# A change to a kernel

A Trainium2 kernel in Tile. Each change is traced through the code before it is run; then its result is given, and at the end why.

## The inputs

From the reference program:

~~~python
D_MODEL = 1024
BATCH = 1
SEQ = 256
DEPTH = 2
DIFF_QK_DIM = 64
DIFF_V_DIM = 2 * DIFF_QK_DIM
N_DIFF_HEADS = (D_MODEL // 2) // DIFF_V_DIM
DIFF_WIDTH = N_DIFF_HEADS * DIFF_V_DIM
SG_GROUP_DIM = 128
N_SG_GROUPS = (D_MODEL // 2) // SG_GROUP_DIM
SG_WIDTH = N_SG_GROUPS * SG_GROUP_DIM
MIX_WIDTH = DIFF_WIDTH + SG_WIDTH
CHUNK = 128
QK_COLS = N_DIFF_HEADS * 2 * DIFF_QK_DIM
IN_COLS = 2 * QK_COLS + DIFF_WIDTH + 2 * SG_WIDTH
ROPE_THETA = 10000.0
Q_BLOCK = 128
N_EXPERT_GROUPS = 4
EXPERTS_PER_GROUP = 8
N_EXPERTS = N_EXPERT_GROUPS * EXPERTS_PER_GROUP
TOP_K_IN_GROUP = 2
D_EXPERT = 512
DEEPNORM_ALPHA = (2.0 * DEPTH) ** 0.25
DEEPNORM_BETA = (8.0 * DEPTH) ** -0.25
LN_EPS = 1e-5
ADA_SCALE = 0.1
kernel_name = "hymba_diffattn_sgmlp_hmoe_deepnorm"
~~~

The reference program's inputs, by name, type and shape:

~~~text
x: float32 [1, 256, 1024]
c: float32 [1, 1024]
w_ada: float32 [2, 1024, 6144]
b_ada: float32 [2, 6144]
w_in: float32 [2, 1024, 2560]
lambda_q1: float32 [2, 64]
lambda_k1: float32 [2, 64]
lambda_q2: float32 [2, 64]
lambda_k2: float32 [2, 64]
subln_g: float32 [2, 128]
sg_ln_g: float32 [2, 4, 128]
sg_ln_b: float32 [2, 4, 128]
w_spatial: float32 [2, 4, 128, 128]
b_spatial: float32 [2, 4, 128]
w_out: float32 [2, 1024, 1024]
ln1_g: float32 [2, 1024]
ln1_b: float32 [2, 1024]
w_group: float32 [2, 1024, 4]
b_group: float32 [2, 4]
w_router: float32 [2, 4, 1024, 8]
b_router: float32 [2, 4, 8]
w_gate: float32 [2, 32, 1024, 512]
w_up: float32 [2, 32, 1024, 512]
w_down: float32 [2, 32, 512, 1024]
ln2_g: float32 [2, 1024]
ln2_b: float32 [2, 1024]
~~~

## The kernel

This version passes the check below. Parts that the changes do not touch are left out, as marked.

~~~python
import math
from contextlib import ExitStack
import concourse.bass as bass
import concourse.tile as tile
from concourse import mybir
from concourse._compat import with_exitstack
F32 = mybir.dt.float32
BF16 = mybir.dt.bfloat16
I32 = mybir.dt.int32
AF = mybir.ActivationFunctionType
ALU = mybir.AluOpType
AX = mybir.AxisListType
PSUM = bass.MemoryType.PSUM
P = 128
SLOTS = 64
RING = 18
FIXED = 4
WIDE = 8
EPS = 1e-5
LNEXP = "natural_log_exp_and_others"
OFF = 1024.0
@with_exitstack
def kernel_body(
    ctx: ExitStack,
    tc: tile.TileContext,
    x, c, w_ada, b_ada, w_in, lambda_q1, lambda_k1, lambda_q2, lambda_k2, subln_g,
    sg_ln_g, sg_ln_b, w_spatial, b_spatial, w_out, ln1_g, ln1_b, w_group, b_group,
    w_router, b_router, w_gate, w_up, w_down, ln2_g, ln2_b, rope_cos, rope_sin,
    out,
):
    nc = tc.nc
    V, S, G, T = nc.vector, nc.scalar, nc.gpsimd, nc.tensor
    L = w_in.shape[0]
    D = x.shape[2]
    NT = x.shape[1]
    NTC = NT // P
    KD = D // P
    DE = w_gate.shape[3]
    KF = DE // P
    NE = w_gate.shape[1]
    NG = w_group.shape[2]
    EG = NE // NG
    NR = NE - FIXED
    UNITS = [[(p0 + j, 64 * j, 64) for j in range(2)] for p0 in range(0, FIXED + WIDE, 2)]
    FOURS = [[(p0 + j, 32 * j, 32) for j in range(4)] for p0 in range(FIXED + WIDE, NE, 4)]
    UNITS += FOURS[:-2] + [FOURS[-1], FOURS[-2]]
    NU = len(UNITS)
    NQ = (NU + 1) // 2
    H = 4
    ALPHA = (2.0 * L) ** 0.25
    HALF = D // 2
    ctx.enter_context(tc.manual_schedule())
    ring = ctx.enter_context(tc.tile_pool(name="ring", bufs=1))
    const = ctx.enter_context(tc.tile_pool(name="const", bufs=1))
    small_pool = ctx.enter_context(tc.tile_pool(name="small", bufs=1))
    TWO = ("mx", "smx", "sgst", "bnst", "mv", "rs", "nm", "attss", "attrs", "adaraw",
           "rs_vln", "rs_yln", "rs_tln", "rs_vat", "rs_yat", "rs_tat")
    class small:
        @staticmethod
        def tile(shape, dt, tag, name):
            return small_pool.tile(shape, dt, tag=tag, name=name, bufs=2 if tag in TWO else 1)
    rows = ctx.enter_context(tc.tile_pool(name="rows", bufs=1))
    pa = ctx.enter_context(tc.tile_pool(name="pa", bufs=2, space=PSUM))
    py = ctx.enter_context(tc.tile_pool(name="py", bufs=4, space=PSUM))
    pm = ctx.enter_context(tc.tile_pool(name="pm", bufs=2, space=PSUM))
    stream = []
    def add(key, src):
        stream.append((key, src))
    def add_k(keys_srcs, halves=(0, 1)):
        for hf in halves:
            for key, w in keys_srcs:
                add(key + (hf,), w.rearrange("(p k) f -> p k f", k=KD)[:, 4 * hf:4 * hf + 4, :])
    ADA_COLS = {"s1": (0, 2048), "g1": (2048, 3072), "s2": (3072, 5120), "g2": (5120, 6144)}
    def add_ada(l, part, ks):
        c0, c1 = ADA_COLS[part]
        n = 2048 // (c1 - c0)
        for k in ks:
            add(("ada", l, part, k), w_ada[l].rearrange("(p k) f -> p k f", k=KD)[:, n * k:n * k + n, c0:c1])
    def add_in(l, secs):
        for s in secs:
            add_k([(("in", l, s), w_in[l][:, s * 512:(s + 1) * 512])])
    def add_out(l):
        for hf in (1, 0):
            for h in range(2):
                src = (w_out[l][hf * 512:(hf + 1) * 512, h * 512:(h + 1) * 512]
                       .rearrange("(k p) f -> p k f", p=P))
                add(("out", l, h, hf), src)
    def down_parts(i):
        if i == NU - 1:
            return [((0, 4), (0, 512)), ((0, 2), (512, 1024)), ((2, 4), (512, 1024))]
        return [((0, 2), (0, 1024)), ((2, 4), (0, 1024))]
    def add_experts(l):
        def of(w, place, k, ks, cs_=None):
            def src(e):
                v = w[l][bass.ds(e, 1)].rearrange("o (p k) f -> p (o k) f", k=k) if place >= FIXED else (
                    w[l, place].rearrange("(p k) f -> p k f", k=k))
                v = v[:, ks[0]:ks[1], :]
                return v if cs_ is None else v[:, :, cs_[0]:cs_[1]]
            return src
# ... lines 100 to 107 left out
    Q_, K_, V_, U_, VS_ = 0, 1, 2, 3, 4
# ... lines 109 to 128 left out
    slots = [ring.tile([P, 4 * 512], F32, tag=f"w{i}", name=f"w{i}") for i in range(RING)]
    free = list(range(RING))
    held, slot_of, taken = {}, {}, {}
    keys = {}
    pos = {"issued": 0, "done": 0}
    later = []
    def pump(limit=RING):
        while pos["issued"] < len(stream) and pos["issued"] - pos["done"] < limit:
            key, src = stream[pos["issued"]]
            slot_of[key] = free.pop(0)
            cond = {}
            if key[0] in ("gate", "up", "down"):
                l, place = key[1], key[2]
                if place >= FIXED and (l, place) not in taken:
                    taken[l, place] = [
                        nc.values_load(keys[l][0:1, i, place - FIXED:place - FIXED + 1],
                                       engines=[mybir.EngineType.SP], min_val=0, max_val=m)
                        for i, m in ((0, NE * NT + NE - 1), (1, NE - 1))]
                if place >= FIXED:
                    cond = {"cond": taken[l, place][0] > NE - 1}
# ... lines 149 to 156 left out
    def done(*keys):
        for key in keys:
            held.pop(key)
            free.append(slot_of.pop(key))
            pos["done"] += 1
        pump()
    class Work:
        def __init__(self, name, sizes):
            self.stack, self.sizes, self.name = ExitStack(), sizes, name
            self.pool = self.stack.enter_context(tc.tile_pool(name=name, bufs=1))
        def tile(self, shape, dt, tag, name, bufs=None):
            return self.pool.tile(shape, dt, tag=tag, name=f"{name}_{self.name}", bufs=bufs or self.sizes.get(tag, 1))
    def front_pool(l):
        return Work(f"front{l}", {"t2": 3, "aT": 2})
    def moe_pool(l):
        return Work(f"moe{l}", {"XT": 3})
    cT = const.tile([P, KD], F32, name="cT")
    nc.sync.dma_start(cT, c.rearrange("o (p k) -> (o p) k", k=KD))
    X = const.tile([P, NTC, KD, P], F32, name="X")
    fp = front_pool(0)
    xin = fp.tile([P, NTC, D], F32, tag="hT", name="xin")
    def Xn(tci, half=None):
        v = X[:, tci] if half is None else X[:, tci, :, half * 64:(half + 1) * 64]
        return v.rearrange("t k p -> t p k")
    badac = const.tile([P, L, 6, KD], F32, name="badac")
    cos = const.tile([P, NTC, 32], F32, name="cos")
    sin = const.tile([P, NTC, 32], F32, name="sin")
# ... lines 184 to 187 left out
    ident = const.tile([P, P], F32, name="ident")
# ... lines 189 to 191 left out
    identb = const.tile([P, P], BF16, name="identb")
    V.tensor_copy(identb, ident)
    maskb = const.tile([P, P], BF16, name="maskb")
# ... lines 195 to 197 left out
    onesb = const.tile([P, P], BF16, name="onesb")
    G.memset(onesb, 1.0)
    upper = const.tile([P, P], BF16, name="upper")
# ... lines 201 to 203 left out
    iota = const.tile([P, SLOTS], F32, name="iota")
    G.iota(iota, pattern=[[1, SLOTS]], base=-int(OFF), channel_multiplier=0,
           allow_small_or_imprecise_dtypes=True)
    desc = const.tile([P, 8], F32, name="desc")
    G.iota(desc, pattern=[[-1, 8]], base=8, channel_multiplier=0, allow_small_or_imprecise_dtypes=True)
    onec = const.tile([P, 1], F32, name="onec")
    G.memset(onec, 1.0)
    def dma(dst, src):
        later.append((dst, src))
    lncol = const.tile([P, 4, L, KD], F32, name="lncol")
    assert L == 2
    R_LN1G, R_LN1B, R_LN2G, R_LN2B, R_ADA, R_SG, R_BS, R_RT, NROW = 0, 2, 4, 6, 8, 12, 14, 15, 16
    rw3 = const.tile([P, D], BF16, name="rw3")
    pick3 = const.tile([P, 32], BF16, name="pick3")
    pick = fp.tile([P, 32], F32, tag="wT", name="pick")
    V.tensor_tensor(pick, ident[:, 0:32], ident[:, 64:96], op=ALU.add)
    V.tensor_tensor(pick3, pick, ident[:, 96:128], op=ALU.add)
    rws = const.tile([NROW, 1], F32, name="rws")
# ... lines 222 to 227 left out
    fold = const.tile([P, NG + NE], F32, name="fold")
    V.tensor_tensor(fold, ident[:, 0:NG + NE], ident[:, 64:64 + NG + NE], op=ALU.add)
    sublnc = const.tile([P, L], F32, name="sublnc")
    selg = const.tile([P, 2], F32, name="selg")
    for i in range(2):
        V.tensor_tensor(selg[:, i:i + 1], ident[:, 64 * i:64 * i + 1], ident[:, 64 * i + 32:64 * i + 33], op=ALU.add)
    wrs = [const.tile([P, KD, NG + NE], F32, name=f"wr{l}") for l in range(L)]
    lam = const.tile([P, L], F32, name="lam")
    stage = {}
    def lam_init(l):
        return 0.8 - 0.6 * math.exp(-0.3 * l)
    def load_spatial(l, fp):
        wsp = fp.tile([P, 4, P], F32, tag="wT", name=f"wsp{l}")
        if l == 0:
            dma(wsp, w_spatial[l].rearrange("g t s -> t g s"))
        else:
            G.dma_start(wsp, w_spatial[l].rearrange("g t s -> t g s"))
        stage["w", l] = wsp
    def spatial_T(l, fp):
        wsp = stage.pop(("w", l))
        G.affine_select(wsp, wsp, pattern=[[0, 4], [-1, P]], base=0, channel_multiplier=1,
                        compare_op=ALU.is_ge, fill=0.0)
        ps = pm.tile([P, 4, P], F32, tag="m", name=f"wTps{l}")
        for g in range(4):
            T.transpose(ps[:, g, :], wsp[:, g, :], ident)
        S.copy(wsp, ps)
        return wsp
    def setup_loads(fp):
        dma(cos, rope_cos.rearrange("(c p) f -> p c f", p=P))
        dma(sin, rope_sin.rearrange("(c p) f -> p c f", p=P))
        rw = fp.tile([NROW, D], F32, tag="zu", name="rw")
# ... lines 259 to 272 left out
        gst = fp.tile([1, 2, 2, L * 64], F32, tag="gr", name="lamst")
# ... lines 274 to 281 left out
        def reorder(l, rg, rr):
            G.tensor_copy(wrs[l][:, :, 0:NG], rg)
            G.tensor_copy(wrs[l][:, :, NG:].rearrange("p k (g e) -> p g k e", g=NG), rr)
        for l in range(L):
            st = fp.tile([P, 3 * P], F32, tag="aT", name=f"rst{l}")
# ... lines 287 to 292 left out
    def setup_compute():
        lst = stage.pop("lam")
        sm = const.tile([1, 2, L], F32, name="lamsm")
# ... lines 296 to 298 left out
        ex = const.tile([1, 2, L], F32, name="lamex")
        S.activation(ex, sm, AF.Exp)
        lr = const.tile([1, L], F32, name="lamrow")
# ... lines 302 to 305 left out
    def setup_lambda():
        lr = stage.pop("lr")
        ps = pm.tile([P, 512], F32, tag="m", name="lamps")
        T.matmul(ps[:, 0:L], onec[0:1, :].to_broadcast([1, P]), lr, start=True, stop=True)
        V.tensor_copy(lam, ps[:, 0:L])
    def scale_rows(fp):
        rw = stage["rw"]
        V.tensor_scalar_mul(rw, rw, rws)
        four = fp.tile([NROW, 4, 32], F32, tag="aT", name="four")
        V.tensor_copy(four, ident[0:NROW, 0:32].unsqueeze(1).to_broadcast([NROW, 4, 32]))
        stage["four"] = four
    def split_rows(fp):
        rw, four = stage.pop("rw"), stage.pop("four")
        for c0 in (0, 512):
            sl = slice(c0, c0 + 512)
            ps = pm.tile([P, 512], F32, tag="m", name="rwps")
# ... lines 322 to 324 left out
            r1 = fp.tile([P, 512], F32, tag="t2", name="rwr")
# ... lines 326 to 329 left out
    def spread(ps, r, c0, n, start, stop):
        T.matmul(ps, pick3[:, r:r + 1].to_broadcast([P, ps.shape[0]]), rw3[:, c0:c0 + n], start=start, stop=stop)
    csl = const.tile([P, KD], F32, name="csl")
    S.activation(csl, cT, AF.Silu)
    def cs(k):
        return csl[:, k:k + 1].to_broadcast([P, 32])
    S.preload_act_table_set(LNEXP)
    modc = const.tile([P, L, 4, KD], F32, name="modc")
    def ada_add(l, first, raw):
        src = 0 if first == 0 else 3
        V.tensor_tensor(modc[:, l, first:first + 2, :], raw, badac[:, l, src:src + 2, :], op=ALU.add)
    def ada_sum(l, part, folded, meanwhile=None):
        ps = pa.tile([P, 512], F32, tag="a", name=f"ada{l}_{part}")
# ... lines 343 to 355 left out
    def ada_cols(l, first, ps, pool):
        r = pool.tile([P, 512], F32, tag="t2", name=f"adar{l}_{first}")
        S.copy(r, ps)
        raw = small.tile([P, 2, KD], F32, tag="adaraw", name=f"adaraw{l}_{first}")
        for k0 in (0, 4):
            tp = pm.tile([64, 4, 2, 2, 32], F32, tag="m", name="adaT")
            for k in range(4):
                T.transpose(tp[:, k].rearrange("p w h c -> p (w h c)"), r[:, k0 + k::KD], ident)
            for h in range(2):
                V.tensor_copy(raw[64 * h:64 * h + 64, :, k0:k0 + 4].rearrange("p w k -> p k w"),
                              tp[:, :, :, h, 0])
        ada_add(l, first, raw)
# ... lines 368 to 393 left out
    def gate_sum(l, part, which, ps=None):
        if ps is None:
            ps = pa.tile([P, 512], F32, tag="a", name=f"gate{l}_{part}")
# ... lines 397 to 410 left out
    def gate_copy(l, which, ps, pool, tag="t2"):
        r = pool.tile([P, 512], F32, tag=tag, name=f"gr{l}_{which}")
        S.copy(r, ps)
        return r
    def gate_finish(full, r):
        for h in range(2):
            ps2 = pm.tile([P, 512], F32, tag="m", name="gtps")
            T.matmul(ps2, selg[:, h:h + 1].to_broadcast([P, P]), r, start=True, stop=True)
            S.activation(full[:, h * 512:(h + 1) * 512], ps2, AF.Identity, bias=onec)
    def rescale_step(h, r, op):
        ps = pm.tile([P, 512], F32, tag="m", name="rsps")
        spread(ps, r, h * 512, 512, True, True)
        for tci in range(NTC):
            V.tensor_tensor(Xn(tci, h), Xn(tci, h), ps.rearrange("t (p k) -> t p k", k=KD), op=op)
    def rescale(rg, rb):
        for h in range(2):
            rescale_step(h, rg, ALU.mult)
            rescale_step(h, rb, ALU.add)
    def affine_cols(l, sub):
        gc = small.tile([P, KD], F32, tag=f"gc{sub}", name=f"gc{l}_{sub}")
        bc = small.tile([P, KD], F32, tag=f"bc{sub}", name=f"bc{l}_{sub}")
        sh, sc = modc[:, l, 2 * sub, :], modc[:, l, 2 * sub + 1, :]
        V.tensor_scalar_add(gc, sc, 1.0)
        if sub == 0 and l == 0:
            V.tensor_copy(bc, sh)
            return gc, bc
        g, b = (lncol[:, 0, l], lncol[:, 1, l]) if sub else (lncol[:, 2, l - 1], lncol[:, 3, l - 1])
        V.tensor_tensor(bc, b, gc, op=ALU.mult)
        V.tensor_tensor(bc, bc, sh, op=ALU.add)
        V.tensor_tensor(gc, gc, g, op=ALU.mult)
        return gc, bc
    def rstd_of(dst, v, scale, shape, nm, meanwhile=None):
        ve = small.tile(shape, F32, tag="rs_v" + nm, name="rsv")
        V.tensor_scalar(ve, v, scale, EPS, op0=ALU.mult, op1=ALU.add)
        y = small.tile(shape, F32, tag="rs_y" + nm, name="rsy")
# ... lines 446 to 449 left out
        t = small.tile(shape, F32, tag="rs_t" + nm, name="rst")
# ... lines 451 to 460 left out
    def mean_rstd(st):
        mv = small.tile([P, 2], F32, tag="mv", name="mv")
        V.bn_aggr(mv, st)
        rs = small.tile([P, 1], F32, tag="rs", name="rs")
        rstd_of(rs, mv[:, 1:2], 1.0, [P, 1], "ln")
        return mv[:, 0:1], rs
    def normalise(tci):
        st = small.tile([P, 2, 6], F32, tag="bnst", name="bnst")
        flat = X[:, tci].rearrange("t k p -> t (k p)")
        for h in range(2):
            V.bn_stats(st[:, h, :], flat[:, h * 512:(h + 1) * 512])
        mu, rs = mean_rstd(st)
        V.tensor_scalar(flat, flat, mu, rs, op0=ALU.subtract, op1=ALU.mult)
    def normalise_psum(tci, ps, st):
        mu, rs = mean_rstd(st)
        nm = small.tile([P, 1], F32, tag="nm", name="nm")
        V.scalar_tensor_tensor(nm, mu, -1.0, rs, op0=ALU.mult, op1=ALU.mult)
        S.activation(Xn(tci, 1), ps[1].rearrange("t (p k) -> t p k", k=KD), AF.Identity, scale=rs, bias=nm)
        V.tensor_scalar(Xn(tci, 0), ps[0].rearrange("t (p k) -> t p k", k=KD), mu, rs,
                        op0=ALU.subtract, op1=ALU.mult)
    def transpose_X(pool, tag, tci, kk):
        ps = pool.tile([P, 4, P], F32, tag=tag, name="hTps")
        for k in range(4):
            T.transpose(ps[:, k, :], X[:, tci, kk + k, :], ident)
        return ps
    def make_hT(dst_k, gc, bc, tci, early=None):
        for kk in range(0, KD, 4):
            ps = early.pop((tci, kk)) if early else transpose_X(pm, "m", tci, kk)
            for i in range(4):
                k = kk + i
                dst = dst_k(k)[:, tci * P:(tci + 1) * P]
                if kk == 0:
                    V.tensor_scalar(dst, ps[:, i, :], gc[:, k:k + 1], bc[:, k:k + 1], op0=ALU.mult, op1=ALU.add)
                else:
                    S.activation(dst, ps[:, i, :], AF.Identity, scale=gc[:, k:k + 1], bias=bc[:, k:k + 1])
    def mixing(l, fp, y_prev, sts):
        hT = fp.tile([P, KD, NT], F32, tag="hT", name="hT")
        def section(l, s, tci):
            ps = pa.tile([P, 512], F32, tag="a", name=f"sec{l}_{s}_{tci}")
            for k in range(KD):
                T.matmul(ps, hT[:, k, tci * P:(tci + 1) * P], held["in", l, s, k // 4][:, k % 4, :],
                         start=(k == 0), stop=(k == KD - 1))
                if tci == NTC - 1 and k % 4 == 3:
                    done(("in", l, s, k // 4))
            return ps
        gc, bc = affine.pop(l) if l else affine_cols(l, 0)
        if l > 0:
            gsum1 = gate_sum(l, "g1", 2)
            normalise_psum(0, y_prev[0], sts[0])
        for tci in range(NTC):
            make_hT(lambda k: hT[:, k], gc, bc, tci, early)
            if tci == 0:
                if l > 0:
# ... lines 514 to 521 left out
        qk = fp.tile([P, 2, H, NT], F32, tag="qk", name="qk")
        rq = {}
        def rope(ps, which, tci):
            pv = ps.rearrange("t (m h f) -> t m h f", h=2, f=32)
            a = fp.tile([P, 8, 2, 32], F32, tag="t2", name="ropea")
            b = fp.tile([P, 8, 2, 32], F32, tag="t2", name="ropeb")
# ... lines 528 to 536 left out
        def qk_T(which, tci):
            a = rq.pop((which, tci))
            ps = pm.tile([P, H, P], F32, tag="m", name="qkTps")
            for h in range(H):
                T.transpose(ps[:, h, :], a[:, h * P:(h + 1) * P], ident)
            S.copy(qk[:, which, :, tci * P:(tci + 1) * P], ps)
        zv = fp.tile([P, NTC, 512], F32, tag="zv", name="zv")
        def vs_part(tci):
            ps = section(l, VS_, tci)
            S.activation(zv[:, tci, :], ps, AF.Gelu)
        def vs_stats():
            mv = small.tile([P, NTC, 4, 2], F32, tag="sgmv", name="sgmv")
            for tci in range(NTC):
                for g in range(4):
                    st = small.tile([P, 6], F32, tag="sgst", name="sgst")
                    V.bn_stats(st, zv[:, tci, g * P:(g + 1) * P])
                    V.bn_aggr(mv[:, tci, g, :], st)
            rs = small.tile([P, NTC, 4], F32, tag="sgrs", name="sgrs")
            rstd_of(rs.rearrange("p c g -> p (c g)"), mv[:, :, :, 1].rearrange("p c g -> p (c g)"), 1.0,
                    [P, NTC * 4], "sg")
            return mv, rs
        def vs_norm(mv, rs):
            for tci in range(NTC):
                for g in range(4):
                    z = zv[:, tci, g * P:(g + 1) * P]
                    V.tensor_scalar(z, z, mv[:, tci, g, 0:1], rs[:, tci, g:g + 1], op0=ALU.subtract, op1=ALU.mult)
            for c0, op in ((0, ALU.mult), (512, ALU.add)):
                ps = pm.tile([P, 512], F32, tag="m", name="sgps")
                spread(ps, R_SG + l, c0, 512, True, True)
                for tci in range(NTC):
                    V.tensor_tensor(zv[:, tci, :], zv[:, tci, :], ps, op=op)
        kcols = [(0, P), (P, 3 * P)]
        es = {}
        def scores(h):
            s_ps = [py.tile([P, 512], F32, tag="s", name=f"s{h}_{m}") for m in range(2)]
# ... lines 572 to 579 left out
            mx = small.tile([P, 2, 2], F32, tag="mx", name="mx")
            e = fp.tile([P, 2, 3 * P], F32, tag="t2", name=f"e{h}")
            sm = small.tile([P, 2, 2], F32, tag="smx", name="smx")
# ... lines 583 to 601 left out
        def a_T(h):
            e = es.pop(h)
            ps = pm.tile([P, 3, P], F32, tag="m", name="aTps")
            for i in range(3):
                T.transpose(ps[:, i, :], e[:, 0, i * P:(i + 1) * P], ident)
            t = fp.tile([P, 3, P], F32, tag="aT", name=f"aT{h}")
            V.tensor_copy(t, ps)
            aTs[h] = t
        def att(h):
            vh = slice(h * P, (h + 1) * P)
            t = aTs.pop(h)
            T.matmul(ovs[0][:, h, :], t[:, 0, :], vv[:, 0, vh], start=True, stop=True)
            T.matmul(ovs[1][:, h, :], t[:, 1, :], vv[:, 0, vh], start=True, stop=False)
            T.matmul(ovs[1][:, h, :], t[:, 2, :], vv[:, 1, vh], start=False, stop=True)
        def att_norm(ov, qc):
            ss = small.tile([P, H], F32, tag="attss", name="attss")
            at = fp.tile([P, H, P], F32, tag="t2", name=f"at{qc}")
            for h in range(H):
                S.activation(at[:, h, :], ov[:, h, :], AF.Square, accum_out=ss[:, h:h + 1])
            rs = small.tile([P, H], F32, tag="attrs", name="attrs")
            rstd_of(rs, ss, 1.0 / P, [P, H], "at")
            V.tensor_tensor(at, ov, rs.unsqueeze(2).to_broadcast([P, H, P]), op=ALU.mult)
            return at
        def att_T(qc, at):
            ps = pm.tile([P, H, P], F32, tag="m", name="attT")
            for h in range(H):
                T.transpose(ps[:, h, :], at[:, h, :], ident)
            V.tensor_scalar(cat[:, :, qc * P:(qc + 1) * P], ps, sublnc[:, l:l + 1], 1.0 - lam_init(l),
                            op0=ALU.mult, op1=ALU.mult)
        def spatial(wT):
            for n in range(NTC):
                ps = py.tile([P, 512], F32, tag="s", name="mix")
                spread(ps, R_BS, l * 512, 512, True, True)
                for g in range(4):
                    T.matmul(ps[:, g * P:(g + 1) * P], zv[:, n, g * P:(g + 1) * P], wT[:, g, :],
                             start=False, stop=True, skip_group_check=True)
                zn = zu[:, :, n * P:(n + 1) * P]
                V.tensor_tensor(zn, zn, ps.rearrange("c (g t) -> c g t", g=4), op=ALU.mult)
        def u_part(g):
            ps = pa.tile([P, 512], F32, tag="a", name=f"u{g}")
            for k in range(KD):
                T.matmul(ps[:, 0:NT], held["in", l, U_, k // 4][:, k % 4, g * P:(g + 1) * P], hT[:, k, :],
                         start=(k == 0), stop=(k == KD - 1))
                if g == 3 and k % 4 == 3:
                    done(("in", l, U_, k // 4))
            S.activation(zu[:, g, :], ps[:, 0:NT], AF.Gelu)
        def rescale_part(i):
            if l == 0:
                return
            h, (r, op) = i // 2, ((R_LN2G, ALU.mult), (R_LN2B, ALU.add))[i % 2]
            ps = pm.tile([P, 512], F32, tag="m", name="rsps")
            spread(ps, r + l - 1, h * 512, 512, True, True)
            row = fp.tile([P, 512], F32, tag="t2", name="rsrow")
            S.copy(row, ps)
            for tci in range(NTC):
                G.tensor_tensor(Xn(tci, h), Xn(tci, h), row.rearrange("t (p k) -> t p k", k=KD), op=op)
        folds = ada_fold(l, "s2")
        def fold_on(n):
            for _ in range(n):
                next(folds, None)
# ... lines 662 to 682 left out
        zu = fp.tile([P, 4, NT], F32, tag="zu", name="zu")
        folds_too = ada_fold_too(l + 1, "s1") if l + 1 < L else iter(())
        def fold_too(n):
            for _ in range(n):
                next(folds_too, None)
# ... lines 688 to 709 left out
        vv = fp.tile([P, NTC, 512], F32, tag="zv", name="vv")
# ... lines 711 to 718 left out
        ovs = [py.tile([P, 512], F32, tag="s", name=f"att{qc}").rearrange("t (h d) -> t h d", h=H) for qc in range(NTC)]
        cg = fp.tile([P, 2, D], F32, tag="hT", name="cg")
# ... lines 721 to 733 left out
        def wo(tci, h, hf):
            w = held["out", l, h, hf]
            if hf == 1:
                o_ps[tci].append(py.tile([P, 512], F32, tag="s", name=f"wo{tci}{h}"))
            for kk in range(4):
                T.matmul(o_ps[tci][h], (cat, zu)[hf][:, kk, tci * P:(tci + 1) * P], w[:, kk, :],
                         start=(hf == 1 and kk == 0), stop=(hf == 0 and kk == 3))
            if tci == NTC - 1:
                done(("out", l, h, hf))
# ... lines 743 to 760 left out
    def residual(tci, h, ps, gt, pool):
        t = pool.tile([P, 512], F32, tag="t2", name="res")
        V.tensor_tensor(t, ps, gt[:, h * 512:(h + 1) * 512], op=ALU.mult)
        xv = Xn(tci, h)
        V.tensor_tensor(xv, xv, t.rearrange("t (p k) -> t p k", k=KD), op=ALU.add)
    def one_hot_max(lg, shape, nm, res):
        red = shape[:-1] + [1]
        n = shape[-1]
        m = small.tile(red, F32, tag="ohm" + nm, name="ohm" + nm)
        oh = small.tile(shape, F32, tag="oh" + nm, name="oh" + nm)
        f = small.tile(red, F32, tag="ohf" + nm, name="ohf" + nm)
# ... lines 772 to 780 left out
    def routing(l, wr, asum, fp):
        Xp = fp.tile([P, KD, 3 * NTC * P // 2], F32, tag="Xp", name="Xp")
        parts = Xp.bitcast(BF16).rearrange("t k (a c d) -> t a c k d", a=3, c=NTC)
        rem = []
        lgT = fp.tile([P, NT], F32, tag="sg", name="lgT")
# ... lines 786 to 788 left out
        ada_cols(l, 2, ada_sum(l, "s2", KD // 2), fp)
        gc, bc = affine_cols(l, 1)
        S.copy(parts[:, 0, 0], X[:, 0])
        rem.append(fp.tile([P, KD, P], F32, tag="eo", name="rem0"))
        G.tensor_tensor(rem[0], X[:, 0], parts[:, 0, 0], op=ALU.subtract)
        S.copy(parts[:, 0, 1], X[:, 1])
        rem.append(fp.tile([P, KD, P], F32, tag="XT", name="rem1"))
        G.tensor_tensor(rem[1], X[:, 1], parts[:, 0, 1], op=ALU.subtract)
        hTs = [fp.tile([P, KD // 2, NT], F32, tag="XT", name=f"hT{i}") for i in range(2)]
        def hk(k):
            return hTs[k // 4][:, k % 4]
        make_hT(hk, gc, bc, 0, early)
        S.copy(parts[:, 1, 0], rem[0])
        G.tensor_tensor(parts[:, 2, 0], rem[0], parts[:, 1, 0], op=ALU.subtract)
        for kk in (0, 4):
            early[1, kk] = transpose_X(py, "s", 1, kk)
        make_hT(hk, gc, bc, 1, early)
        S.copy(parts[:, 1, 1], rem[1])
        G.tensor_tensor(parts[:, 2, 1], rem[1], parts[:, 1, 1], op=ALU.subtract)
        rem.clear()
        NL = NG + NE
        ps = pa.tile([P, 512], F32, tag="a", name="rt")
        for k in range(0, KD, 2):
            for j in range(2):
                T.matmul(ps[64 * j:64 * j + NL, 0:NT], wr[:, k + j, :], hk(k + j),
                         start=(k == 0), stop=(k == KD - 2))
        V.tensor_copy(lgT[0:NL], ps[0:NL, 0:NT])
        S.copy(lgT[64:64 + NL], ps[64:64 + NL, 0:NT])
        ps2 = pa.tile([P, 512], F32, tag="a", name="rt2")
        lgp = ps2[:, 0:NTC * NL].rearrange("p (c n) -> p c n", c=NTC)
# ... lines 819 to 821 left out
        lgbig = fp.tile([P, NTC, NL + 2 * NE], F32, tag="wt", name="lgbig")
# ... lines 823 to 831 left out
        ge = small.tile(sh3, F32, tag="ge", name="ge")
        def experts_of_groups():
            yield from one_hot_max(le, sh4, "a", ra)
            yield V.scalar_tensor_tensor(le2, ra[1], -3.0e38, le, op0=ALU.mult, op1=ALU.add)
            yield from one_hot_max(le2, sh4, "b", rb)
            yield V.tensor_tensor(both, ra[1], rb[1], op=ALU.add)
        def group():
            yield from one_hot_max(gl, sh3, "g", rg)
            yield V.tensor_tensor(ge, gl, rg[0].to_broadcast(sh3), op=ALU.subtract)
# ... lines 841 to 844 left out
        S.activation(ge, ge, AF.Exp)
        mk = small.tile(sh4, BF16, tag="mk", name="mk")
        V.tensor_tensor(mk, both, goh.unsqueeze(3).to_broadcast(sh4), op=ALU.mult)
        mkf = mk.rearrange("p c g e -> p c (g e)")
        ps3 = pa.tile([P, 512], F32, tag="a", name="rt3")
        pos_ps = ps3[:, 0:NTC * NE].rearrange("p (c e) -> p c e", e=NE)
        T.matmul(pos_ps[:, 0, :], upper, mkf[:, 0, :], start=True, stop=True)
        T.matmul(pos_ps[:, 1, :], upper, mkf[:, 1, :], start=True, stop=False)
        T.matmul(pos_ps[:, 1, :], onesb, mkf[:, 0, :], start=False, stop=True)
        cnt_ps = ps3[:, NTC * NE:NTC * NE + NE]
        T.matmul(cnt_ps, onesb, mkf[:, 0, :], start=True, stop=False)
        T.matmul(cnt_ps, onesb, mkf[:, 1, :], start=False, stop=True)
        posm = small.tile([P, NTC, NE], F32, tag="posm", name="posm")
        V.scalar_tensor_tensor(posm, mkf, -OFF, pos_ps, op0=ALU.mult, op1=ALU.add)
        def rest(pool):
            dv = small.tile([P, NTC, NG], F32, tag="dv", name="dv")
            V.tensor_tensor(dv, rb[0].rearrange("p c g o -> p c (g o)"), ra[0].rearrange("p c g o -> p c (g o)"),
                            op=ALU.subtract)
            S.activation(dv, dv, AF.Exp)
            gp = small.tile([P, NTC, 1], F32, tag="gp", name="gp")
            V.tensor_reduce(gp, ge, axis=AX.X, op=ALU.add)
            V.reciprocal(gp, gp)
            V.tensor_tensor(goh, goh, gp.to_broadcast(sh3), op=ALU.mult)
            w1 = small.tile(sh3, F32, tag="w1", name="w1")
            V.tensor_scalar_add(w1, dv, 1.0)
            V.reciprocal(w1, w1)
            V.tensor_tensor(w1, w1, goh, op=ALU.mult)
            V.tensor_tensor(dv, w1, dv, op=ALU.mult)
            comb = small.tile(sh4, F32, tag="comb", name="comb")
            V.tensor_tensor(comb, ra[1], w1.unsqueeze(3).to_broadcast(sh4), op=ALU.mult)
            V.tensor_tensor(rb[1], rb[1], dv.unsqueeze(3).to_broadcast(sh4), op=ALU.mult)
            V.tensor_tensor(comb, comb, rb[1], op=ALU.add)
            combf = comb.rearrange("p c g e -> p c (g e)")
            pc = pool.tile([P, NTC + 4, NE], F32, tag="wt", name="pc")
            V.tensor_copy(pc[:, 0:NTC + 1, :].rearrange("p c e -> p (c e)"), ps3[:, 0:(NTC + 1) * NE])
            return combf, pc
        def places(comb, pc, pool, done_):
            key, rank, more = (pc[:, NTC + 1 + i, :] for i in range(3))
            sh = [P, NR, NR]
            yield V.scalar_tensor_tensor(key, pc[:, NTC, :], float(NE), iota[:, 0:NE], op0=ALU.mult, op1=ALU.add)
            one = pool.tile(sh, BF16, tag="eo", name="one")
            kr, rr = key[:, FIXED:], rank[:, FIXED:]
            yield V.tensor_tensor(one, kr.unsqueeze(1).to_broadcast(sh), kr.unsqueeze(2).to_broadcast(sh), op=ALU.is_gt)
            yield V.tensor_reduce(rr, one, axis=AX.X, op=ALU.add)
            V.memset(more[:, 0:FIXED], 32.0)
            V.tensor_scalar(more[:, FIXED:], rr, float(WIDE), 32.0, op0=ALU.is_lt, op1=ALU.mult)
            V.tensor_scalar_add(rr, rr, -OFF)
            yield V.tensor_tensor(one, rr.unsqueeze(1).to_broadcast(sh),
                                  iota[:, 0:NR].unsqueeze(2).to_broadcast(sh), op=ALU.is_equal)
            prod = pool.tile(sh, F32, tag="XT", name="prod")
            kt = small.tile([1, 2, NR], I32, tag="cn", name="cn")
            for i, (src, dst) in enumerate(((kr, key), (iota[:, FIXED:NE], rank))):
                V.tensor_tensor(prod[0:1], one[0:1], src[0:1].unsqueeze(1).to_broadcast([1, NR, NR]), op=ALU.mult)
                V.tensor_reduce(dst[0:1, FIXED:], prod[0:1], axis=AX.X, op=ALU.add)
                yield V.tensor_scalar_add(kt[:, i, :], dst[0:1, FIXED:], OFF)
            keys[l] = kt
            V.tensor_tensor(pc[:, 0:NTC + 1, :], pc[:, 0:NTC + 1, :],
                            more.unsqueeze(1).to_broadcast([P, NTC + 1, NE]), op=ALU.subtract)
            ovc = small.tile([P, NTC, NE], F32, tag="ovc", name="ovc")
            V.scalar_tensor_tensor(ovc, pc[:, 0:NTC, :], 32.0, comb, op0=ALU.is_ge, op1=ALU.mult)
            cm = small.tile([P, 1], F32, tag="cm", name="cm")
            V.tensor_reduce(cm, pc[:, NTC, :], axis=AX.X, op=ALU.max)
            V.tensor_scalar_add(cm, cm, 32.0)
            ci = small.tile([P, 1], I32, tag="ci", name="ci")
            yield V.tensor_copy(ci, cm)
            done_["over"] = ovc, ci
            for nm, src in (("pos", posm), ("comb", comb)):
                for tci in range(NTC):
                    yield V.tensor_tensor(prod, one, src[:, tci, FIXED:].unsqueeze(1).to_broadcast(sh), op=ALU.mult)
                    yield V.tensor_reduce(src[:, tci, FIXED:], prod, axis=AX.X, op=ALU.add)
                done_[nm] = True
        hTs.clear()
        return gc, bc, Xp, posm, rest, places, gsum
    def spill(l, gc, bc, Xp, ovc, ci, gt, mp):
        n = nc.values_load(ci[0:1, 0:1], min_val=0, max_val=NT + 32)
        with tc.If(n > SLOTS):
            parts = Xp.bitcast(BF16).rearrange("t k (a c d) -> t a c k d", a=3, c=NTC)
            for k in range(KD):
                ps = pa.tile([P, 512], F32, tag="a", name="ovh")
                for tci in range(NTC):
                    for a in range(3):
                        T.matmul(ps[:, tci * P:(tci + 1) * P], parts[:, a, tci, k, :], identb,
                                 start=(a == 0), stop=(a == 2))
                S.activation(Xp[:, k, 0:NT], ps[:, 0:NT], AF.Identity, scale=gc[:, k:k + 1], bias=bc[:, k:k + 1])
            with tc.For_i(0, NE, 1) as e:
                for kk in range(KF):
                    f0 = kk * P
                    wg = mp.tile([P, KD, P], F32, tag="XT", name="ovg", bufs=3)
                    G.dma_start(wg, w_gate[l][bass.ds(e, 1), :, f0:f0 + P].rearrange(
                        "o (p k) f -> p (o k) f", k=KD))
                    wu = mp.tile([P, KD, P], F32, tag="XT", name="ovu", bufs=3)
                    G.dma_start(wu, w_up[l][bass.ds(e, 1), :, f0:f0 + P].rearrange(
                        "o (p k) f -> p (o k) f", k=KD))
                    wd = [mp.tile([P, 512], F32, tag=tag, name=f"ovd_{tag}", bufs=1) for tag in ("a", "aT")]
                    for h in range(2):
                        G.dma_start(wd[h], w_down[l][bass.ds(e, 1), f0:f0 + P, h * 512:(h + 1) * 512].rearrange(
                            "o p f -> p (o f)"))
                    gps = pa.tile([P, 512], F32, tag="a", name="ovgp")
                    ups = pa.tile([P, 512], F32, tag="a", name="ovup")
                    for ps, w in ((gps, wg), (ups, wu)):
                        for k in range(KD):
                            T.matmul(ps[:, 0:NT], w[:, k, :], Xp[:, k, 0:NT], start=(k == 0), stop=(k == KD - 1))
                    aT = mp.tile([P, NT], F32, tag="sg", name="ova", bufs=1)
                    S.activation(aT, gps[:, 0:NT], AF.Silu)
                    V.tensor_tensor(aT, aT, ups[:, 0:NT], op=ALU.mult)
                    for tci in range(NTC):
                        for h in range(2):
                            ps = pm.tile([P, 512], F32, tag="m", name="ovps")
                            T.matmul(ps, aT[:, tci * P:(tci + 1) * P], wd[h], start=True, stop=True)
                            t = mp.tile([P, 512], F32, tag="t2", name="ovt")
                            V.tensor_scalar_mul(t, ps, ovc[:, tci, bass.ds(e, 1)])
                            V.tensor_tensor(t, t, gt[:, h * 512:(h + 1) * 512], op=ALU.mult)
                            xv = Xn(tci, h)
                            V.tensor_tensor(xv, xv, t.rearrange("t (p k) -> t p k", k=KD), op=ALU.add)
    def last_rows(l, mp):
        fg = mp.tile([P, D], F32, tag="XT", name="fing", bufs=3)
        fb = mp.tile([P, D], F32, tag="Xp", name="finb")
        for row, r in ((fg, R_LN2G + l), (fb, R_LN2B + l)):
            for h in range(2):
                ps = pm.tile([P, 512], F32, tag="m", name="finps")
                spread(ps, r, h * 512, 512, True, True)
                (V.tensor_copy if h else S.copy)(row[:, h * 512:(h + 1) * 512], ps)
        return fg, fb
    def experts(l, gc, bc, Xp, posm, rest, places, gsum, mp):
        Gs, Ws, XTs = {}, {}, {}
        parts = Xp.bitcast(BF16).rearrange("t k (a c d) -> t a c k d", a=3, c=NTC)
        def selection(q):
            g = mp.tile([P, NTC, 2 * P], BF16, tag="G", name=f"G{q}")
            for u, unit in enumerate(UNITS[2 * q:2 * q + 2]):
                (p0, _, w), n = unit[0], len(unit)
                sh = [P, NTC, n, w]
                V.tensor_tensor(g[:, :, u * P:(u + 1) * P].rearrange("p c (e s) -> p c e s", s=w),
                                iota[:, 0:w].unsqueeze(1).unsqueeze(1).to_broadcast(sh),
                                posm[:, :, p0:p0 + n].unsqueeze(3).to_broadcast(sh), op=ALU.is_equal)
            Gs[q] = g
        def weights(q):
            t = mp.tile([P, NTC, 2 * P], F32, tag="W", name=f"W{q}")
            for u, unit in enumerate(UNITS[2 * q:2 * q + 2]):
                (p0, _, w), n = unit[0], len(unit)
                sh = [P, NTC, n, w]
                cols = slice(u * P, (u + 1) * P)
                V.tensor_tensor(t[:, :, cols].rearrange("p c (e s) -> p c e s", s=w),
                                Gs[q][:, :, cols].rearrange("p c (e s) -> p c e s", s=w),
                                comb[:, :, p0:p0 + n].unsqueeze(3).to_broadcast(sh), op=ALU.mult)
            Ws[q] = t
        def gather(q, js=(0, 1)):
            g = Gs[q]
            nj = len(js)
            for j in js:
                XTs[2 * q + j] = mp.tile([P, KD, P], F32, tag="XT", name=f"XT{2 * q + j}", bufs=3)
            for kk in range(0, KD, 2):
                ps = pm.tile([P, 2, 2, P], F32, tag="m", name="gps")[:, :, 0:nj, :]
                for k in (kk, kk + 1):
                    for a in range(3):
                        for tci in range(NTC):
                            T.matmul(ps[:, k - kk].rearrange("p j s -> p (j s)"), parts[:, a, tci, k, :],
                                     g[:, tci, js[0] * P:(js[-1] + 1) * P], start=(a == 0 and tci == 0), stop=(a == 2 and tci == NTC - 1))
                for k in (kk, kk + 1):
                    for i, j in enumerate(js):
                        dst = XTs[2 * q + j][:, k, :]
                        if kk % 4 == 0:
                            V.tensor_scalar(dst, ps[:, k - kk, i, :], gc[:, k:k + 1], bc[:, k:k + 1],
                                            op0=ALU.mult, op1=ALU.add)
                        else:
                            S.activation(dst, ps[:, k - kk, i, :], AF.Identity,
                                         scale=gc[:, k:k + 1], bias=bc[:, k:k + 1])
        y = [[py.tile([P, 512], F32, tag="s", name=f"y{tci}{h}") for h in range(2)] for tci in range(NTC)]
        wts, eos, fin = {}, {}, None
        st = small.tile([P, NTC, 2, 6], F32, tag="bnst2", name="bnst2")
        def proj(i, nm):
            xt = XTs[i]
            ps = pa.tile([P, 512], F32, tag="a", name=f"{nm}{i}")
            for k in range(KD):
                for place, c0, w in UNITS[i]:
                    T.matmul(ps[c0:c0 + w], xt[:, k, c0:c0 + w],
                             held[nm, l, place, k // 4][:, k % 4, :], start=(k == 0), stop=(k == KD - 1))
                if k % 4 == 3:
                    done(*[(nm, l, place, k // 4) for place, _, _ in UNITS[i]])
            return ps
        def scatter(i, tci, hs=(0, 1)):
            wt, eo = wts[i], eos[i]
            for h in hs:
                T.matmul(y[tci][h], wt[:, tci, :], eo[:, h, :],
                         start=(i == 0), stop=(i == NU - 1))
        def add_x():
            for tci in range(NTC):
                for h in range(2):
                    T.matmul(y[tci][h], ident, Xn(tci, h), start=False, stop=False)
        def w_T(i):
            w = Ws[i // 2]
            ps = pm.tile([P, NTC, P], F32, tag="m", name="wtps")
            for tci in range(NTC):
                T.transpose(ps[:, tci, :], w[:, tci, (i % 2) * P:(i % 2 + 1) * P], ident)
            t = mp.tile([P, NTC, P], F32, tag="wt", name=f"wt{i}", bufs=1)
            S.copy(t, ps)
            wts[i] = t
        gr = gate_copy(l, 5, gsum, mp)
        selection(0)
        gather(0, (0,))
        comb, pc = rest(mp)
        gt2 = rows.tile([P, D], F32, tag="row", name=f"gt{l}")
        weights(0)
        placed = {}
        sort = places(comb, pc, mp, placed)
        def sort_on(until):
            while until not in placed and next(sort, None) is not None:
                pass
        sort_on("over")
        for i in range(NU):
            gps = proj(i, "gate")
            sg = mp.tile([P, 512], F32, tag="sg", name=f"sg{i}", bufs=1)
            S.activation(sg, gps, AF.Silu)
            if i % 2 == 1 and i // 2 + 1 < NQ:
                gather(i // 2 + 1, range(len(UNITS[i + 1:i + 3])))
            last = i == NU - 1
            if last:
                scatter(i - 1, 0)
                scatter(i - 1, 1)
            ups = proj(i, "up")
            XTs.pop(i)
            a = mp.tile([P, 512], F32, tag="a", name=f"act{i}", bufs=1)
            V.tensor_tensor(a, sg, ups, op=ALU.mult)
            if i == 0:
                gate_finish(gt2, gr)
                gather(0, (1,))
            if i % 2 == 0 and i // 2 + 1 < NQ:
                if i == 0:
                    sort_on("pos")
                selection(i // 2 + 1)
            if 0 < i and not last:
                scatter(i - 1, 0)
            ps = pm.tile([P, KF, P], F32, tag="m", name="atps")
            for kk in range(KF):
                T.transpose(ps[:, kk, :], a[:, kk::KF], ident)
            aT = mp.tile([P, KF, P], F32, tag="aT", name=f"eaT{i}", bufs=1)
            V.tensor_copy(aT, ps)
            if i > 0:
                if not last:
                    scatter(i - 1, 1)
                wts.pop(i - 1)
                eos.pop(i - 1)
            w_T(i)
            if i % 2 == 1 and i // 2 + 1 < NQ:
                weights(i // 2 + 1)
            if i == 0:
                sort_on("comb")
            eo = mp.tile([P, 2, 512], F32, tag="eo", name=f"eo{i}", bufs=1)
            eos[i] = eo
            dps = [pm.tile([P, 512], F32, tag="m", name="dps") for h in range(2)]
            for part in down_parts(i):
                ks, cs_ = part
                for kk in range(*ks):
                    for h in range(cs_[0] // 512, cs_[1] // 512):
                        c0 = h * 512 - cs_[0]
                        for place, s0, w in UNITS[i]:
                            T.matmul(dps[h][s0:s0 + w], aT[:, kk, s0:s0 + w],
                                     held["down", l, place, part][:, kk - ks[0], c0:c0 + 512],
                                     start=(kk == 0), stop=(kk == KF - 1))
                done(*[("down", l, place, part) for place, _, _ in UNITS[i]])
                for h in range(cs_[0] // 512, cs_[1] // 512):
                    if ks[1] == KF:
                        V.tensor_tensor(eo[:, h, :], dps[h], gt2[:, h * 512:(h + 1) * 512], op=ALU.mult)
                if last and part == ((0, 2), (512, 1024)):
                    for tci in range(NTC):
                        scatter(i, tci, (0,))
                    for tci in range(NTC):
                        V.bn_stats(st[:, tci, 0, :], y[tci][0])
            if i == NU - 3:
                rescale(R_LN1G + l, R_LN1B + l)
            if i == NU - 2:
                add_x()
                if l + 1 == L:
                    fin = last_rows(l, mp)
                if l + 1 < L:
                    affine[l + 1] = affine_cols(l + 1, 0)
        S.preload_act_table_set(LNEXP)
        for tci in range(NTC):
            scatter(NU - 1, tci, (1,))
            V.bn_stats(st[:, tci, 1, :], y[tci][1])
        sts = [st[:, tci] for tci in range(NTC)]
        return y, sts, fin
    y, sts = None, None
    early, affine = {}, {}
    for l in range(L):
        if l == 0:
            copies = setup_loads(fp)
            pump()
            for f in copies:
                f()
            def x_in():
                for tci in range(NTC):
                    (V.tensor_copy if tci else S.copy)(X[:, tci], xin[:, tci].rearrange("t (p k) -> t k p", k=KD))
            def first_X(k):
                if k == 3:
                    x_in()
                elif k == 5:
                    for tci in range(NTC):
                        for kk in (0, 4):
                            early[tci, kk] = transpose_X(py, "s", tci, kk)
            ada_cols(0, 0, ada_sum(0, "s1", 0, first_X), fp)
            del xin
        else:
            fp = front_pool(l)
            load_spatial(l, fp)
        asum = mixing(l, fp, y, sts)
        fp.stack.close()
        mp = moe_pool(l)
        gc, bc, Xp, posm, rest, places, gsum = routing(l, wrs[l], asum, mp)
        y, sts, fin = experts(l, gc, bc, Xp, posm, rest, places, gsum, mp)
        if l + 1 == L:
            fg, fb = fin
            mv = small.tile([P, NTC, 2], F32, tag="fmv", name="fmv")
            for tci in range(NTC):
                V.bn_aggr(mv[:, tci, :], sts[tci])
            rs = small.tile([P, NTC], F32, tag="frs", name="frs")
            os = [mp.tile([P, D], F32, tag="XT", name=f"o{tci}", bufs=3) for tci in range(NTC)]
            pieces = [(tci, h, slice(h * 512, (h + 1) * 512)) for tci in range(NTC) for h in range(2)]
            def centre():
                for tci, h, cs in pieces:
                    yield V.scalar_tensor_tensor(os[tci][:, cs], y[tci][h], mv[:, tci, 0:1], fg[:, cs],
                                                 op0=ALU.subtract, op1=ALU.mult)
            centred = centre()
            rstd_of(rs, mv[:, :, 1], 1.0, [P, NTC], "fin", centred)
            for _ in centred:
                pass
            for tci, h, cs in pieces:
                o = os[tci][:, cs]
                V.scalar_tensor_tensor(o, o, rs[:, tci:tci + 1], fb[:, cs], op0=ALU.mult, op1=ALU.add)
                (nc.sync if h else S).dma_start(out[0, tci * P:(tci + 1) * P, cs], o)
        mp.stack.close()
_INS = ['x', 'c', 'w_ada', 'b_ada', 'w_in', 'lambda_q1', 'lambda_k1', 'lambda_q2', 'lambda_k2', 'subln_g',
        'sg_ln_g', 'sg_ln_b', 'w_spatial', 'b_spatial', 'w_out', 'ln1_g', 'ln1_b', 'w_group', 'b_group',
        'w_router', 'b_router', 'w_gate', 'w_up', 'w_down', 'ln2_g', 'ln2_b']
_OUTS = [((1, 256, 1024), 'float32')]
def _rope_tables(seq, dim):
    import numpy as _np
    inv = 1.0 / (_np.float32(10000.0) ** (_np.arange(0, dim, 2, dtype=_np.float32) / _np.float32(dim)))
    ang = _np.arange(seq, dtype=_np.float32)[:, None] * inv[None, :].astype(_np.float32)
    return _np.cos(ang).astype(_np.float32), _np.sin(ang).astype(_np.float32)
def kernel(**inputs):
    import numpy as _np
    import concourse.bacc as _bacc
    import concourse.tile as _tile
    from concourse import mybir as _mybir
    from concourse.bass_utils import run_bass_kernel_spmd as _run
    nc = _bacc.Bacc("TRN2", target_bir_lowering=False, num_devices=1)
    arrays, args = {}, []
    def take(name, a):
        arrays[f"in_{name}_dram"] = a
        args.append(nc.dram_tensor(f"in_{name}_dram", a.shape, _mybir.dt.from_np(a.dtype),
                                   kind="ExternalInput").ap())
# ... lines 1196 to 1200 left out
    for i, (shape, dtype) in enumerate(_OUTS):
        args.append(nc.dram_tensor(f"out_{i}_dram", shape, _mybir.dt.from_np(_np.dtype(dtype)),
# ... lines 1203 to 1208 left out
~~~

## The check

Each version is built for the chip and then run in the instruction-level simulator with its race detector on. The run must end, and the outputs must be finite and agree with the reference within bounds. A version can fail by a data race, a semaphore race, a deadlock, NaN or inf, wrong values, a read of memory that it has not written, or a refusal by the build. The simulator fills memory that was never written with NaN and refuses most reads of bytes that still belong to an earlier tile. Tile gives a tile its slot at its first write; tiles of one tag take their slots in the order in which the code first writes them, while other ready work may be reordered; a deadlock over slots is found when the kernel is built.

## Change 1, to the kernel above

~~~diff
--- before.py
+++ after.py
@@ -13,7 +13,7 @@
 PSUM = bass.MemoryType.PSUM
 P = 128
 SLOTS = 64
-RING = 18
+RING = 17
 FIXED = 4
 WIDE = 8
 EPS = 1e-5
@@ -935,7 +935,7 @@
                     wu = mp.tile([P, KD, P], F32, tag="XT", name="ovu", bufs=3)
                     G.dma_start(wu, w_up[l][bass.ds(e, 1), :, f0:f0 + P].rearrange(
                         "o (p k) f -> p (o k) f", k=KD))
-                    wd = [mp.tile([P, 512], F32, tag=tag, name=f"ovd_{tag}", bufs=1) for tag in ("a", "aT")]
+                    wd = [mp.tile([P, 512], F32, tag=tag, name=f"ovd_{tag}", bufs=1) for tag in ("ova1", "ova2")]
                     for h in range(2):
                         G.dma_start(wd[h], w_down[l][bass.ds(e, 1), f0:f0 + P, h * 512:(h + 1) * 512].rearrange(
                             "o p f -> p (o f)"))
@@ -1112,6 +1112,7 @@
             if i == NU - 3:
                 rescale(R_LN1G + l, R_LN1B + l)
             if i == NU - 2:
+                spill(l, gc, bc, Xp, *placed["over"], gt2, mp)
                 add_x()
                 if l + 1 == L:
                     fin = last_rows(l, mp)
~~~

### Trace

1. Hunks.
   - `RING = 17`: one `w{i}` ring tile fewer; `free`, `slots` and the default `limit=RING` of `pump` shrink.
   - In `spill`, `wd` moves from tags `"a"`, `"aT"` to new tags `"ova1"`, `"ova2"` in the moe pool, bufs=1.
   - In `experts`, at `i == NU - 2`, `spill(l, gc, bc, Xp, *placed["over"], gt2, mp)` is called before `add_x()`. It touches Xp, X, XT, `sg`, `t2`, PSUM tags `a` and `m`, registers and control flow.

2. Space. A ring tile is 4·512·4 = 8192 bytes per partition. Each new tag holds [P,512] F32 = 2048 bytes, 4096 in all. The moe phase shrinks by 4096 bytes and every other phase by 8192. `XT`, `sg` and `t2` in `spill` reuse tags with the same or larger tiles: `t2` is [P,512] in `gate_copy`, and `sg` is [P,512] against `ova`'s [P,256]. No growth.

3. Can 17 ring slots starve a consumer? A four-expert unit's `proj` needs 4 places × 2 halves = 8 tiles. It returns 4 at `k % 4 == 3`, and each `done` pumps again. Its down part needs 4 tiles at a time; the last unit's parts likewise. `wo` holds four `out` tiles, and a section holds two until tci 1. These sit well under 17. Stream order inside `add_experts`, the ada folds and `pump` is partly left out; no printed line needs an eighteenth tile.

4. Call arguments. `sort_on("over")` runs before the unit loop, and `done_["over"] = ovc, ci` stores two tiles, so the unpacking fills `ovc, ci`; `gt2` lands on `gt`. `gt2` is written by `gate_finish` at i = 0. `ovc` and `ci` are written by VectorE inside `places`, in small tags used by no other tile in this layer. `ovc` is taken before the `pos` and `comb` permutations, so it is in original expert order, which is what `bass.ds(e, 1)` indexes.

5. Loop position. UNITS has 6 pairs and 5 fours: NU = 11, NQ = 6. At i = 9, `i // 2 + 1` = 5 < 6, so `gather(5, range(1))` wrote XT10 and read `parts` for the last time. Does `spill` damage Xp too early? It overwrites Xp only after that gather in program order, and Tile tracks the overlap.

6. Inside Xp, per k there are 384 fp32 = 768 bf16. The write to `Xp[:, k, 0:NT]` covers bf16 0–511, the a = 0 and 1 terms of that k only. The six matmuls reading that k fill `ps` first, and the activation reads `ps`. For k = 0, 3, 7 no other k is touched. Both operands are bf16, and the tci 0 group ends before tci 1's `start` clears the bank bits, so no partial sum is lost.

7. Slots. XT has 3 buffers; XT10 is live until proj(10), XT8 and XT9 are finished. Does the loop jam? kk = 0 takes two slots for `wg` and `wu`; kk = 1 to 3 reuse them once those matmuls finish. Two suffice. `ova1`/`ova2` rotate once per kk after their `ovps` matmuls. `sg9` was read by the act9 multiply, and `gr` is long dead in `t2`. `last_rows` then takes `fing` from XT with XT10 pinned and `finb` from `Xp` after Xp's final reader: both get slots.

8. PSUM. All four `py` banks hold y, open across the branch. `spill` uses only `pa` (2) and `pm` (2). At that point `gps`, `ups` and both `dps` of i = 9 have been read: `eo` was written from `dps` in the down loop. Tiles have separate banks, so y's bits survive, as the Trainium skill's zero region is bank by quadrant.

9. Values. Capacity is 64 for places with `more` = 32 and 32 otherwise. `cm` = max(count − more) + 32, so `n > SLOTS` means some expert overflows, and `ovc` keeps exactly pos − more ≥ 32. The result is at least 0 and at most 288, matching `min_val`/`max_val`. X receives the addition after `rescale` at i = 8 and before `add_x` sends X into y, so the branch adds the same gated term as `eo`. With 16 assignments per expert on average the branch is probably skipped.

10. Control flow. Could the branch form a cycle? Ring DMAs ahead of it depend on consumers that also stand ahead; later ones depend on later consumers. XT10 and y are complete or merely held. All engines load `n` from the same word; Tile supplies the semaphores and the back-edge barrier. GpSimd only issues DMAs, touching no PSUM. Activations in the branch are Identity and Silu, the latter already used by the unit loop. Register demand with the SP values in `taken` cannot be totalled from the printed lines.

11. Forecast: no fault found. The riskiest access is the Xp overwrite beside live `parts`; it is closed by `gather(i // 2 + 1, ...)` preceding it at i = 9 and by per-k reads. Remaining doubt lies in the build's handling of the new conditional loop and in the unseen stream order at 17 slots.

Verdict before the run: it passes the check (chance of passing: 77 in 100).

### Result

The version deadlocked.

~~~text
DeadlockException: Deadlock detected!
Tile ovg_moe0_3530 (needed by I-3453, BassTileConditionalBlock from kernel.py::920) is waiting for a slot of tag 'XT' of pool 'moe0' (bufs=3); only 1 of that tag's slots is held (by XT10_moe0_3212), but this control-flow block can't start until as many are free as its body uses.
If the tiles on a line above must be live at the same time, raise bufs= for their tag or give some of them another tag.
  line 1205, in kernel: with _tile.TileContext(nc) as tc:
~~~

## Trying a fix

The message puts the fault on tag 'XT' of pool 'moe0', bufs=3: XT10 holds one slot, so two are free, and the conditional block cannot start until its body's whole need is free. At i = 9 `gather(5, range(1))` has written XT10, whose reader `proj(10)` follows the added `spill` call. In `spill`, `wg` and `wu` are created in each of KF = 4 passes of `kk`: eight XT tiles, which can rotate through all three slots. The block therefore evidently asks for three, although only two weights are needed at once. The added call sets this off. A repair can limit the body to two XT slots or find another home. Creating the pair once before `kk` needs no space and keeps XT10 and the call's place.

~~~diff
--- before.py
+++ after.py
@@ -928,10 +928,10 @@
                 S.activation(Xp[:, k, 0:NT], ps[:, 0:NT], AF.Identity, scale=gc[:, k:k + 1], bias=bc[:, k:k + 1])
             with tc.For_i(0, NE, 1) as e:
+                wg = mp.tile([P, KD, P], F32, tag="XT", name="ovg", bufs=3)
+                wu = mp.tile([P, KD, P], F32, tag="XT", name="ovu", bufs=3)
                 for kk in range(KF):
                     f0 = kk * P
-                    wg = mp.tile([P, KD, P], F32, tag="XT", name="ovg", bufs=3)
                     G.dma_start(wg, w_gate[l][bass.ds(e, 1), :, f0:f0 + P].rearrange(
                         "o (p k) f -> p (o k) f", k=KD))
-                    wu = mp.tile([P, KD, P], F32, tag="XT", name="ovu", bufs=3)
                     G.dma_start(wu, w_up[l][bass.ds(e, 1), :, f0:f0 + P].rearrange(
                         "o (p k) f -> p (o k) f", k=KD))
~~~

The body now creates two XT tiles, matching the two slots beside XT10. Later DMAs into `wg` and `wu` overwrite live tiles, so Tile must order them after the previous pass's matmuls; the loop's back edge covers the next expert. SBUF does not grow. The tags `sg`, `t2`, `ova1` and `ova2` have their single slots free, and both banks of `pa` and `pm` are free. A second fault in registers or the conditional loop could still have been hidden. Chance of passing: 83 in 100.

The patched version passed the check.

The pass confirms that a body with two XT tiles fits beside `XT10`, and it exposed no second fault; it does not show that the check took the branch, and the patched version was not run on a chip. The patch cures the fault for the check. The loop now does without a third XT slot, which `XT10` holds here in any case, so a `wg` load cannot run ahead of the matmuls that read the previous `wg`. `RING = 17` and the new `wd` tags were not tested alone.

## Why change 1 failed

Tile schedules an `If` block as one unit, so the slots for the tiles that this body creates (at most `bufs` per tag) must be free at its entry, whether or not the branch is taken at run time. A slot whose release lies behind the block cannot count. `XT10` is such a holder, since its last readers are the projections of the next unit. Before the change no printed line called `spill`, so its XT allocations met no such demand.

On a chip. The build stops while the instructions are being ordered, so no program exists and nothing reaches a chip.

The trace in hindsight. Step 7 went wrong at "kk = 1 to 3 reuse them once those matmuls finish. Two suffice." Two slots are enough for the weights needed at one time, but the step judged tiles in an `If` body as if they were straight-line code. It did not check the demand at the block's entry, with `XT10` live across it.

Step 10 asked about a cycle and dismissed it with "XT10 and y are complete or merely held"; for XT, being held across the block is what mattered. Step 11 then ranked the Xp overwrite as the riskiest point. The deciding fact was in step 7 itself: "XT10 is live until proj(10)". The patched version keeps that order and lowers the body's demand instead.

To carry over. When a change puts a Tile `If` or loop that creates tiles inside its body into a pipeline, count, per tag, the slots its body uses (one for each tile it uses, at most `bufs`) against `bufs` minus the tiles that it does not use, that are live across the block and released only after it; reuse between trips inside the body cannot be relied on to lower that demand.
